# A change to a kernel

A Trainium2 kernel in Tile. Each change is traced through the code before it is run; then its result is given, and at the end why.

## The inputs

From the reference program:

~~~python
D_MODEL = 1024
BATCH = 1
SEQ = 256
DEPTH = 2
N_A_LAYERS = DEPTH // 2
N_B_LAYERS = DEPTH - N_A_LAYERS
N_DENSE = (DEPTH + 1) // 2
N_MOE = DEPTH // 2
RWKV_HEAD = 64
RWKV_HEADS = D_MODEL // RWKV_HEAD
DECAY_LORA = 64
AAA_LORA = 64
GATE_LORA = 160
LNX_EPS = 64e-5
ATTN_HEAD = 64
GROUP_HEADS = 8
DILATED_GROUPS = ((128, 1), (512, 4), (2048, 16))
N_GROUPS = len(DILATED_GROUPS)
Q_WIDTH = N_GROUPS * GROUP_HEADS * ATTN_HEAD
ATTN_OUT = GROUP_HEADS * ATTN_HEAD
Q_BLOCK = 128
ROPE_THETA = 10000.0
D_FF = 2816
N_EXPERTS = 8
TOP_K = 2
D_FF_EXPERT = 3584
MOE_BLOCK = 256
DEEPNORM_ALPHA = (2 * DEPTH) ** 0.25
DEEPNORM_BETA = (8 * DEPTH) ** -0.25
LN_EPS = 1e-5
SUB_MOD = DEPTH * 2 * 3 * D_MODEL
ADA_WIDTH = SUB_MOD + 2 * D_MODEL
kernel_name = 'yoco_rwkv7_dilated_attn_moe'
~~~

The reference program's inputs, by name, type and shape:

~~~text
x: float32 [1, 256, 1024]
c: float32 [1, 1024]
ada_w: float32 [1024, 14336]
ada_b: float32 [14336]
ln_g: float32 [2, 2, 1024]
ln_b: float32 [2, 2, 1024]
rw_mu: float32 [1, 6, 1024]
rw_w_rkv: float32 [1, 1024, 3072]
rw_w0: float32 [1, 1024]
rw_w1: float32 [1, 1024, 64]
rw_w2: float32 [1, 64, 1024]
rw_a0: float32 [1, 1024]
rw_a1: float32 [1, 1024, 64]
rw_a2: float32 [1, 64, 1024]
rw_g1: float32 [1, 1024, 160]
rw_g2: float32 [1, 160, 1024]
rw_k_k: float32 [1, 1024]
rw_k_a: float32 [1, 1024]
rw_r_k: float32 [1, 16, 64]
rw_lnx_g: float32 [1, 1024]
rw_lnx_b: float32 [1, 1024]
rw_w_out: float32 [1, 1024, 1024]
kv_w: float32 [1024, 3072]
attn_w_q: float32 [1, 1024, 1536]
attn_w_o: float32 [1, 512, 1024]
ffn_w_gu: float32 [1, 1024, 5632]
ffn_w_down: float32 [1, 2816, 1024]
moe_router: float32 [1, 1024, 8]
moe_w_gu: float32 [1, 8, 1024, 7168]
moe_w_down: float32 [1, 8, 3584, 1024]
~~~

## The kernel

This version passes the check below. Parts that the changes do not touch are left out, as marked.

~~~python
import math
from contextlib import ExitStack
import numpy as np
import concourse.bass as bass
import concourse.tile as tile
from concourse import mybir
from concourse._compat import with_exitstack
import concourse._compat as _compat
def _warn_once_fixed(msg, *args, **kwargs):
    pass
_compat.warn_once_per_call_stack = _warn_once_fixed
try:
# ... lines 13 to 21 left out
OP = mybir.AluOpType
# ... lines 23 to 73 left out
        sl = slice(tt * 128, tt * 128 + 128)
# ... lines 75 to 78 left out
def tile_kernel(ctx: ExitStack, tc: tile.TileContext, cst_d, att_d, x, c, ada_w, ada_b, ln_g, ln_b, mu, w_rkv,
# ... lines 80 to 106 left out
    class Engine:
        def __init__(self, real, nm):
            self.real, self.nm = real, nm
        def cost(self, op, o, w, start):
# ... lines 111 to 139 left out
            if self.nm == "SC":
                return 55 + n * 0.82 + (0 if op == "copy" else 80)
# ... lines 142 to 165 left out
    V, SC, GP, PE = Engine(nc.vector, "V"), Engine(nc.scalar, "SC"), Engine(nc.gpsimd, "GP"), Engine(nc.tensor, "PE")
# ... lines 167 to 171 left out
    ps_pool = [ps_stack.enter_context(tc.tile_pool(name="ps", bufs=1, space=PSUM))]
# ... lines 173 to 176 left out
    def mmt(j=None, shape=(128, 512)):
        if j is None:
# ... lines 179 to 190 left out
    rawr = ctx.enter_context(tc.tile_pool(name="rawr", bufs=2, reuse_waits="tile"))
    rawa = ctx.enter_context(tc.tile_pool(name="rawa", bufs=2, reuse_waits="tile"))
# ... lines 193 to 199 left out
        return [ringed(("raw", j, i), 1, pool.tile([128, shape[1] // h, shape[2]], F32, name="raw", tag=tag))
                for i in range(h)]
# ... lines 202 to 238 left out
    ps = pst((128, 120))
# ... lines 240 to 246 left out
    ps = pst((128, 112))
# ... lines 248 to 251 left out
        V.tensor_scalar(v_, v_, 1.0, None, op0=OP.add)
# ... lines 253 to 256 left out
    def ada_end(idx, ps):
        yield SC, ps
        row = adap.tile([128, 256], F32, name="row")
        SC.copy(row, ps[:, 0:256])
# ... lines 261 to 269 left out
    def ada_pe(idx, get_raw, get_ps, n):
        rws, ps = [], None
        for q in range(8):
            while len(rws) < min(q + RAWA, 8):
                rws.append(get_raw(idx, len(rws)))
            if ps is None:
# ... lines 276 to 279 left out
            for c0 in range(0, 256, n):
                yield PE, rws[q]
                for g in range(4):
                    PE.matmul(ps[g * 32:g * 32 + 32, c0:c0 + n], cs_act[:, q:q + 1].to_broadcast([128, 32]),
# ... lines 284 to 288 left out
        ps = get_ps()
# ... lines 290 to 294 left out
        return ringed("rawr", 2, rawr.tile([128, kk, n], F32, name="raw", tag="raw"))
    def ada_raw(idx, q):
        rw = ringed("rawa", RAWA, rawa.tile([128, 1, D], F32, name="rawa", tag="raw"))[:, 0]
        load(rw, ada_w[q * 128:(q + 1) * 128, idx * D:(idx + 1) * D])
        return rw
    def ada_task(idx):
# ... lines 301 to 313 left out
        for _ in ada_sum(idx, acc, pst):
# ... lines 315 to 352 left out
    def bcast_steps(idx, o, get_ps):
        for hf in range(2):
            yield PE, mods[idx]
            ps = get_ps()
            for i in range(4):
                k = hf * 4 + i
                PE.matmul(ps[:, i * 128:(i + 1) * 128], mods[idx][:, k:k + 1].to_broadcast([128, 128]), ident,
                          start=True, stop=True)
            yield SC, ps
            SC.copy(o[:, hf * 512:(hf + 1) * 512], ps)
    def bcast_mod(idx, pool):
        bg_until(idx)
        o = pool.tile([128, D], F32, name="gate1", bufs=1)
        for _ in bcast_steps(idx, o, pst):
# ... lines 367 to 369 left out
    def split(raw, kk, n, every=0):
# ... lines 371 to 374 left out
        SC.copy(hi, raw)
        cnt[0] += 1
        e = GP if cnt[0] <= gp_to[0] else V
        e.tensor_tensor(lo, raw, hi.bitcast(F32), op=OP.subtract)
        return hi, lo
    def mm3(ps, lh, ll, rh, rl, start, stop):
        PE.matmul(ps, lh, rh, start=start, stop=False)
        PE.matmul(ps, lh, rl, start=False, stop=False)
        PE.matmul(ps, ll, rh, start=False, stop=stop)
# ... lines 384 to 400 left out
    def proj2(xh, xl, w, K, n0, n, first=False, mid=()):
        pss = [mmt() for _ in range(2)]
# ... lines 403 to 407 left out
        for k, hi, lo in wstream(w, K, n0, n):
            mm(0, k, hi, lo)
            if first:
# ... lines 411 to 419 left out
    def proj_wide(xh, xl, w, K, last=4, stream=None, mid=(), late=None):
        pss = [[mmt() for _ in range(2)] for _ in range(2)]
# ... lines 422 to 443 left out
    def ln_rsqrt(var):
# ... lines 445 to 448 left out
        V.tensor_scalar(i, v.bitcast(I32), 1, None, op0=OP.logical_shift_right)
        yield V, i
        V.tensor_scalar(y.bitcast(I32), i, -1.0, float(0x5f3759df - (1 << 22) + (1 << 30)), op0=OP.mult, op1=OP.add)
        for _ in range(3):
# ... lines 453 to 457 left out
    def pn_norm(t, yps, gate1, u, sc=()):
        st = small.tile([128, 2, 6], F32, name="bnst", bufs=2)
        for hf in range(2):
# ... lines 461 to 466 left out
            V.bn_stats(st[:, hf], u[:, csl])
        mv = small.tile([128, 2], F32, name="bnmv", bufs=2)
        yield V, st
        V.bn_aggr(mv, st)
# ... lines 471 to 483 left out
    def pn_mod(t, u, mods, get_ps, get_tmp):
        for hf in range(2):
# ... lines 486 to 490 left out
            for A, B, sink in mods:
                tmp = get_tmp(hf)
                for i in range(4):
# ... lines 494 to 496 left out
                    if e is V:
# ... lines 498 to 506 left out
    def hl_sink(hi, lo):
        def sink(t, hf, tmp):
            sl = slice(t * 128, (t + 1) * 128)
            yield SC, tmp
            SC.copy(hi[:, hf * 4:hf * 4 + 4, sl], tmp)
# ... lines 512 to 520 left out
        V.tensor_tensor(B, B, sh, op=OP.add)
# ... lines 522 to 524 left out
    up = rw_stack.enter_context(tc.tile_pool(name="up", bufs=2, reuse_waits="tile"))
    a_stack = ExitStack()
    ap_ = a_stack.enter_context(tc.tile_pool(name="ap", bufs=1, reuse_waits="tile"))
    cst2 = up.tile([128, CW - 384], F32, name="cst2", bufs=1)
# ... lines 529 to 535 left out
    zero = up.tile([1, 256], mybir.dt.bfloat16, name="zero", tag="L0t34", bufs=1)
    GP.memset(zero, 0.0)
    xload = [up.tile([128, D], F32, name=f"xload{t}", tag=f"ksb{t}", bufs=1) for t in range(2)]
# ... lines 539 to 546 left out
    for idx in range(2):
        for _ in ada_pe(idx, raw0, pst, 256):
# ... lines 549 to 552 left out
    for t in range(2):
        for hf in range(2):
# ... lines 555 to 558 left out
            SC.copy(hT[:, hf * 4:hf * 4 + 4, t * 128:(t + 1) * 128], ps)
# ... lines 560 to 566 left out
    vtmp = up.tile([128, 2, 2, S], F32, name="vtmp", tag="g2t", bufs=1)
# ... lines 568 to 574 left out
        for j, (kind, c_, i, q) in enumerate(parts):
# ... lines 576 to 598 left out
    def splitter():
        for j, (kind, c_, i, q) in enumerate(parts):
# ... lines 601 to 608 left out
            SC.copy(hi, rw)
# ... lines 610 to 623 left out
    def vtile():
        vn[0] = (vn[0] + 1) % 8
        return ringed(("v", vn[0]), 1, up.tile([128, S], F32, name="vbuf", tag=vtags[vn[0]], bufs=1))
    def kvar_task():
        for k in range(8):
# ... lines 629 to 635 left out
            SC.copy(xh, v)
# ... lines 637 to 640 left out
    def k_task():
# ... lines 642 to 653 left out
        for t in range(2):
            o = up.tile([128, D], F32, name=f"ksb{t}", tag=f"ksb{t}", bufs=1)
            for cg in range(2):
                yield (SC if cg else V), kps[t][cg]
                (SC.copy if cg else V.tensor_copy)(o[:, cg * 512:(cg + 1) * 512], kps[t][cg])
            ksb.append(o)
    def rvvar_task(i):
        xh, xl = xv[i]
        for k in range(8):
# ... lines 663 to 665 left out
            GP.tensor_tensor(v, xxT[:, k], muT[:, i, k:k + 1].to_broadcast([128, S]), op=OP.mult)
            GP.tensor_tensor(v, v, hT[:, k], op=OP.add)
            yield SC, vtmp[i // 2]
            SC.copy(xh[:, k], v)
# ... lines 670 to 672 left out
    lw1 = up.tile([128, 8, 64], F32, name="lw1", tag="L0BKn", bufs=1)
    la1 = up.tile([128, 8, 64], F32, name="la1", tag="L1BKn", bufs=1)
    lg1 = [up.tile([128, 4, 160], F32, name="lg1", tag=f"L{j}SM", bufs=1) for j in range(2)]
    w2t = up.tile([128, D], F32, name="w2t", bufs=1)
    a2t = up.tile([65, D], F32, name="a2t", bufs=1)
    lw = up.tile([128, S], F32, name="lw", bufs=1)
    la = up.tile([65, S], F32, name="la", bufs=1)
    lga = up.tile([128, S], F32, name="lga", bufs=1)
# ... lines 681 to 684 left out
    def lora_task():
        psw, psa, psg, psg2 = (ringed(("ps", j), 1, ps_pool[0].tile([128, S], F32, name="psb", tag=f"psb{j}"))
                               for j in range(4))
# ... lines 688 to 704 left out
        SC.copy(la[0:64], psa)
# ... lines 706 to 711 left out
        g2t.append(up.tile([128, D], F32, name="g2t", tag="g2t", bufs=1))
        SY.dma_start(g2t[0], g2[0, 0:128])
    LANES = 4
    ST, ST_n = {}, {}
    rows, rsb, vsb, done = {}, {}, {}, {}
    yg = []
    def row_tiles(c_):
        csl = slice(c_ * 256, (c_ + 1) * 256)
        o = []
        for nm, src, n in (("kk", k_k[0], 2), ("ka", k_a[0], 2), ("rk", r_k.rearrange("l h n -> l (h n)")[0], 1),
                           ("lg", lnx_g[0], 2), ("lb", lnx_b[0], 2)):
            o.append(ringed(("row", nm), n, up.tile([128, 256], F32, name=f"row_{nm}", bufs=n)))
# ... lines 724 to 727 left out
    def halves(fn):
        fn(slice(0, 64), 0)
        fn(slice(64, 128), 1)
    def bc4(ap, sl=slice(0, 128)):
        return ap[sl].unsqueeze(1).to_broadcast([sl.stop - sl.start, 4, 64])
    def rep(ap):
        return ap.unsqueeze(2).to_broadcast([128, 4, 64])
    def unit(i, lane):
        c_, t = divmod(i, 2)
# ... lines 737 to 744 left out
        def lt(nm, tag, shape=(128, 256)):
            return ringed((lane, tag), 1, up.tile(list(shape), F32, name=f"{nm}_{i}", tag=f"L{lane}{tag}", bufs=1))
        def lps(shape):
            return ringed(("ps", lane), 1, ps_pool[0].tile(list(shape), F32, name="psb", tag=f"psb{lane}"))
        def l4(nm, tag):
            return lt(nm, tag, (128, 4, 64))
        def mm64(ps, lh, rh):
            for h in range(4):
                for ch in range(2):
                    sl = slice(ch * 64, ch * 64 + 64)
                    PE.matmul(ps[sl, h], lh(sl, ch, h), rh(sl, ch, h), start=True, stop=True)
        def newton(v, nm):
            i_ = lt(nm + "i", "n0", (128, 4)).bitcast(I32)
            y = lt(nm + "y", "n1", (128, 4))
            a = lt(nm + "a", "n2", (128, 4))
# ... lines 760 to 774 left out
        z = lps((128, 2, 256))
        PE.matmul(z[:, 0], lw[0:65, tsl], w2t[0:65, csl], start=True, stop=True)
        PE.matmul(z[:, 1], la[:, tsl], a2t[:, csl], start=True, stop=True)
        kQ = lt("kQ", "t34", (128, 2, 256))
        kkr = kQ[:, 0]
        yield GP, k_
        GP.tensor_tensor(kkr, k_, bkk, op=OP.mult)
        yield SC, z
        sg = lt("sg", "t0")
        SC.activation(sg, z[:, 0], AF.Tanh, scale=0.5)
        ta = lt("ta", "t1")
        SC.activation(ta, z[:, 1], AF.Tanh, scale=0.5)
        yield PE, sg
        cs = lps((128, 256))
        PE.matmul(cs, triI, sg, start=True, stop=True)
        yield V, ta
        k2 = lt("k2", "t6")
        V.scalar_tensor_tensor(k2, ta, -1.0, bka, op0=OP.add, op1=OP.mult)
        yield SC, cs
        P = lt("P", "t2")
        SC.activation(P, cs, AF.Exp, scale=-0.5 * KAPPA, bias=biasP)
        Q = kQ[:, 1]
        SC.activation(Q, cs, AF.Exp, scale=0.5 * KAPPA, bias=biasQ)
        yield V, cs
        V.tensor_tensor(sg, cs, sg, op=OP.subtract)
        yield V, k2
        V.scalar_tensor_tensor(k2, k2, 2.0, k_, op0=OP.add, op1=OP.mult)
        yield SC, sg
        SC.activation(sg, sg, AF.Exp, scale=-0.5 * KAPPA, bias=biasE)
        yield SC, kkr
        sq = lt("sq", "t5")
        SC.activation(sq, kkr, AF.Square)
        yield PE, P
        pcp = lps((128, 2, 2))
        for h in range(4):
            hs = slice((h % 2) * 64, (h % 2) * 64 + 64)
            PE.matmul(pcp[hs, h // 2], P[:, h * 64:(h + 1) * 64], sel, start=True, stop=True)
        yield V, sq
        ss = lt("ss", "s0", (128, 4))
        V.reduce_sum(ss, h4(sq), axis=AX.X)
        yield SC, pcp
        PC = lt("PC", "s1", (128, 2, 2))
        SC.copy(PC, pcp)
# ... lines 818 to 821 left out
        V.tensor_tensor(h4(kkr), h4(kkr), rep(rn), op=OP.mult)
# ... lines 823 to 826 left out
        V.tensor_tensor(kkr, kkr, Q, op=OP.mult)
# ... lines 828 to 831 left out
        V.tensor_tensor(R, r_, P, op=OP.mult)
        yield GP, r_
        rk = lt("rk", "t5")
        GP.tensor_tensor(rk, r_, brk, op=OP.mult)
        done[0, c_] = done.get((0, c_), 0) + 1
        yield PE, A, R
        ART = lt("ART", "ART", (128, 2, 2, 2, 64))
        ps = lps((128, 2, 2, 2, 64))
# ... lines 840 to 843 left out
        BKn = lt("BKn", "BKn", (128, 2, 256))
        halves(lambda sl, ch: V.scalar_tensor_tensor(BKn[sl, ch], ta[sl], 1.0, kkr[sl], op0=OP.add, op1=OP.mult))
        yield V, k2, Q
        V.tensor_tensor(BKn[64:128, 0], k2[0:64], Q[0:64], op=OP.mult)
        V.tensor_tensor(BKn[0:64, 1], k2[64:128], Q[64:128], op=OP.mult)
        yield SC, ps
        for a in range(2):
            SC.copy(ART[:, :, :, a, :], ps[:, a])
        yield PE, BKn
        BKT = lt("BKT", "BS", (128, 2, 2, 128))
        ps = lps((128, 2, 2, 128))
        for p in range(2):
            for ch in range(2):
                PE.transpose(ps[:, p, ch], BKn[:, ch, p * 128:(p + 1) * 128], ident)
        yield SC, ps
        SC.copy(BKT, ps)
        SM = lt("SM", "SM", (128, 2, 4, 128))
        for par in range(2):
            sl = slice(par * 64, par * 64 + 64)
            yield PE, BKT, ART
            ps = lps((128, 2, 2, 128))
            for ch in range(2):
                for pr in range(2):
                    PE.matmul(ps[:, ch, pr], BKT[sl, pr, ch, :], ART[sl, pr, ch].rearrange("q a t -> q (a t)"),
                              start=True, stop=True)
            for ch in range(2):
                yield V, ps
                V.tensor_tensor(SM[:, ch, par::2, :], ps[:, ch], smask.unsqueeze(1).to_broadcast([128, 2, 128]),
                                op=OP.mult)
        yield GP, k2, rk
        GP.tensor_tensor(rk, rk, k2, op=OP.mult)
        def tr32(E):
            T = l4("T", "t2")
            V.transpose(T.rearrange("p h n -> p (h n)"), E.rearrange("p h n -> p (h n)"))
            return T
        E = l4("E", "t0")
        yield V, SM
        halves(lambda sl, ch: V.tensor_tensor(E[sl], SM[sl, ch, :, 0:64], bc4(lmT1, sl), op=OP.mult))
        yield V, E
        V.tensor_tensor(E, E, bc4(i64), op=OP.add)
        yield V, E
        T = tr32(E)
        for b in (2, 4, 8, 16):
            yield PE, SM, T
            ps = lps((128, 4, 64))
            mm64(ps, lambda sl, ch, h: SM[sl, ch, h, 0:64], lambda sl, ch, h: T[sl, h])
            yield SC, ps
            X = l4("X", "t1")
            SC.copy(X, ps)
            yield PE, X
            ps = lps((128, 4, 64))
            mm64(ps, lambda sl, ch, h: X[sl, h], lambda sl, ch, h: E[sl, h])
            yield V, ps
            V.copy_predicated(E, bc4(lmT[b].bitcast(mybir.dt.uint32)), ps)
            yield V, E
            T = tr32(E)
        yield PE, T
        X = l4("X", "t1")
        ps = lps((128, 4, 32))
        for h in range(4):
            for ch in range(2):
                s0, s1 = slice(ch * 64, ch * 64 + 32), slice(ch * 64 + 32, ch * 64 + 64)
                PE.matmul(ps[s1, h], SM[s0, ch, h, 32:64], T[s0, h, 0:32], start=True, stop=True,
                          tile_position=(ch * 64, ch * 64 + 32))
        yield SC, ps
        for ch in range(2):
            s1 = slice(ch * 64 + 32, ch * 64 + 64)
            SC.copy(X[s1, :, 0:32], ps[s1])
        yield PE, X
        ps = lps((128, 4, 32))
        for h in range(4):
            for ch in range(2):
                s0, s1 = slice(ch * 64, ch * 64 + 32), slice(ch * 64 + 32, ch * 64 + 64)
                PE.matmul(ps[s0, h], X[s1, h, 0:32], E[s1, h, 32:64], start=True, stop=True,
                          tile_position=(ch * 64 + 32, ch * 64))
        yield V, ps
        for ch in range(2):
            s0 = slice(ch * 64, ch * 64 + 32)
            V.tensor_copy(E[s0, :, 32:64], ps[s0])
        yield V, rk
        bon = lt("bon", "s2", (128, 4))
        V.reduce_sum(bon, h4(rk), axis=AX.X)
        V.tensor_scalar(bon, bon, 0.5, None, op0=OP.mult)
        yield lambda: (c_, t) in vsb
        v_ = vsb[c_, t]
        yield SC, v_
        SV = lt("SV", "BS", (128, 2, 256))
        SC.copy(SV[64:128, 0], v_[0:64])
        SC.copy(SV[0:64, 1], v_[64:128])
        yield GP,
        GP.memset(SV[0:64, 0], 0.0)
# ... lines 935 to 956 stand in the diff
                PE.matmul(ps[sl, h], E[sl, h], U[sl, h], start=True, stop=True)
            yield SC, ps
# ... lines 959 to 992 stand in the diff
        GP.tensor_tensor(v_, v_, blb, op=OP.add)
        yield V, Y
        sm = lt("ysum", "s0", (128, 4))
        V.reduce_sum(sm, Y, axis=AX.X)
        yield V, sm
        V.tensor_scalar(sm, sm, -1.0 / 64.0, None, op0=OP.mult)
        yield V, sm
        V.tensor_tensor(Y, Y, rep(sm), op=OP.add)
        yield SC, Y
        yf = Y.rearrange("p h n -> p (h n)")
        sq = lt("ysq", "t1")
        SC.activation(sq, yf, AF.Square)
        yield V, sq
        ss = lt("yss", "s0", (128, 4))
        V.reduce_sum(ss, h4(sq), axis=AX.X)
        yield V, ss
        V.tensor_scalar(ss, ss, 1.0 / 64.0, LNX_EPS, op0=OP.mult, op1=OP.add)
        rn = yield from newton(ss, "yn")
        yield V, rn
        V.tensor_tensor(Y, Y, rep(rn), op=OP.mult)
        yield GP, Y
        GP.tensor_tensor(yf, yf, blg, op=OP.mult)
        yield V, yf, v_
        V.tensor_tensor(yf, yf, v_, op=OP.add)
        done[2, c_] = done.get((2, c_), 0) + 1
        yield PE, lga
        gps = lps((128, 256))
        PE.matmul(gps, lga[:, tsl], g2t[0][:, csl], start=True, stop=False)
        PE.matmul(gps, lgb[:, tsl], w2t[96:128, csl], start=False, stop=True, tile_position=(96, 0))
        yield V, yf, gps
        V.tensor_tensor(yf, yf, gps, op=OP.mult)
        yield lambda: yg
        yield PE, yf
        ps = lps((128, 2, 128))
        for p in range(2):
            PE.transpose(ps[:, p], yf[:, p * 128:(p + 1) * 128], ident)
        yield SC, ps
        SC.copy(yg[0][:, ksl, tsl], ps)
        yield V, ps, yg[0]
        V.tensor_tensor(yg[1][:, ksl, tsl], ps, yg[0][:, ksl, tsl].bitcast(F32), op=OP.subtract)
        done["y", c_] = done.get(("y", c_), 0) + 1
    def rv_task():
        yield lambda: len(ksb) == 2
        for j, (kind, c_, i, q) in enumerate(parts):
            if kind != "rv":
                continue
            xh, xl = xv[i]
            yield lambda: j in fed
            hi, lo = fed[j]
            if q == 0:
                ps = [mmt(t)[:, 0:256] for t in range(2)]
            yield lambda: xvn[i] > q * 4 + 3
            yield PE, hi, lo, xl, ps[0], ps[1]
            for k in range(4):
                kk = q * 4 + k
                for t in range(2):
                    tsl = slice(t * 128, (t + 1) * 128)
                    mm3(ps[t], xh[:, kk, tsl], xl[:, kk, tsl], hi[:, k], lo[:, k], kk == 0, kk == 7)
            nused[0] = j + 1
            if q == 1:
                yield lambda: c_ < 2 or done.get((i, c_ - 2), 0) == 2
                for t in range(2):
                    yield SC, ps[t]
                    o = up.tile([128, 256], F32, name=f"{'r' if i == 0 else 'v'}sb{t}", bufs=2)
                    SC.copy(o, ps[t])
                    (rsb if i == 0 else vsb)[c_, t] = o
    def yg_task():
        yield lambda: len(vsb) >= 2
        yg.append(ap_.tile([128, 8, S], F32R, name="ygh", tag="hT"))
        yg.append(ap_.tile([128, 8, S], F32R, name="ygl", tag="xxT"))
    ops_, wo_n = [], [0, 0]
    pre, un = {}, []
    def wo_task():
        yield lambda: len(vsb) == 8 and "gate" in pre
        ops_.extend([mmt(t * 2 + hf) for hf in range(2)] for t in range(2))
        for k, t, hfs in [(k, t, (0, 1)) for k in range(6) for t in range(2)] + [
                (k, t, (hf,)) for t in range(2) for hf in range(2) for k in (6, 7)]:
            yield lambda: 24 + k in fed
            hi, lo = fed[24 + k]
            yield lambda: done.get(("y", k // 2), 0) > t
# ... lines 1073 to 1080 left out
    def pre_task():
# ... lines 1082 to 1084 left out
        for nm, tag, src in (("gb", "ksb0", ln_g), ("bb", "ksb1", ln_b)):
            pre[nm] = up.tile([128, D], F32, name=nm, tag=tag, bufs=1)
# ... lines 1087 to 1091 left out
        o = up.tile([128, D], F32, name="gate1", tag="L0SM", bufs=1)
# ... lines 1093 to 1095 left out
    def pn_task(t):
# ... lines 1097 to 1102 left out
        tmp = up.tile([128, 2, 4, 128], F32, name="modtmp", tag=("w2t", "g2t")[t], bufs=1)
# ... lines 1104 to 1107 left out
                          lambda hf: ringed(("ps", lanes[hf]), 1, ps_pool[0].tile([128, 4, 128], F32, name="psb",
                                                                                  tag=f"psb{lanes[hf]}")),
# ... lines 1110 to 1117 left out
            rw = raw_get(2, 512) if q < 2 else ringed("rawa", RAWA, rawa.tile([128, 2, 512], F32, name="rawa", tag="raw"))
            load(rw, f_gu[0, q * 256:(q + 1) * 256, 0:512].rearrange("(k p) n -> p k n", p=128))
            f0raw.append(rw)
    def f0_split_task():
        for q, ready in enumerate((lambda: done.get(("y", 2), 0) == 2 and done.get((0, 3), 0) == 2,
# ... lines 1123 to 1126 left out
            for i, w in enumerate(("whi", "wlo")):
                if q < 2:
                    o.append(up.tile([128, 2, 512], F32R, name=w, tag=(("L1SM", "a2t"), ("L2SM", "L3SM"))[q][i], bufs=1))
                else:
                    o.append(ringed(w, 2, whl.tile([128, 2, 512], F32R, name=w, tag=w)))
            SC.copy(o[0], f0raw[q])
# ... lines 1133 to 1137 left out
        sl = slice(t * 128, (t + 1) * 128)
# ... lines 1139 to 1146 left out
    def spin(others, n_units=0, idle=None, ahead=()):
# ... lines 1148 to 1151 left out
        while True:
# ... lines 1153 to 1159 left out
            for k_, (order, g, need) in tasks.items():
# ... lines 1161 to 1163 left out
                if need is None or callable(need):
# ... lines 1165 to 1168 left out
                if best is None or (at, order) < best[0]:
                    best = ((at, order), k_)
            for k_ in [k_ for k_, v in tasks.items() if v[2] is None]:
# ... lines 1172 to 1175 left out
            if best is None:
# ... lines 1177 to 1182 left out
    def keep_clock(at):
# ... lines 1184 to 1186 left out
        ps = None
        for _ in range(40):
            while past and past[0][0] < clk["PE"] - TICK:
                past.pop(0)
            n = sum(v for _, v in past)
            if not (clk["PE"] + DUM < at or clk["PE"] + GAP < at and n < TH or n < FORCE and _ < 2 and not tail):
                return
            ps = ps or (mmt(3, (128, 256)) if not tail else ringed(("ps", lane_of[5]), 1, ps_pool[0].tile(
                [128, 256], F32, name="psb", tag=f"psb{lane_of[5]}")))
# ... lines 1196 to 1201 left out
        def get(self, shape=None):
            j = min(self.free, key=lambda j: used.get(self.last.get(j), 0.0))
            self.free.remove(j)
            t_ = self.make(j, shape)
            if self.key != "rawp":
                ringed((self.key, j), 1, t_)
            self.last[j] = (t_[-1] if self.key == "rawp" else t_).tensor.name
            return j, t_
# ... lines 1210 to 1229 left out
    ps_pool.append(ctx.enter_context(tc.tile_pool(name="ps2", bufs=1, space=PSUM)))
# ... lines 1231 to 1249 left out
    def f_tr(t, j, nb, s_):
        ps = pst((128, 4, 128))
        for i in range(nb):
            PE.transpose(ps[:, i], s_[:, i * 128:(i + 1) * 128], ident)
        sl = slice(t * 128, (t + 1) * 128)
        SC.copy(fh[:, j * 4:j * 4 + nb, sl], ps[:, :nb])
# ... lines 1256 to 1308 left out
    hss = Slots("hs", 4, lambda j, shape: tpl.tile([128, 768], F32, name="hs", tag=qtags[j]))
# ... lines 1310 to 1329 left out
    def mod2_task(t, q):
        A, B = (Aq, Bq) if q else (Akv, Bkv)
        sl = slice(t * 128, (t + 1) * 128)
        for hf in range(2):
            yield lambda: (t, hf) in psT and tmps.ok()
            j, ps, _ = psT[t, hf]
            jt, tmp = tmps.get()
            for i in range(4):
# ... lines 1338 to 1340 left out
                if e is V:
# ... lines 1342 to 1349 left out
            SC.copy(hi, tmp)
# ... lines 1351 to 1370 left out
    def wsplit_task():
        for p in range(2 * NR + 4):
# ... lines 1373 to 1383 left out
            SC.copy(hi, src)
# ... lines 1385 to 1390 left out
    def pj_task():
        for n, (kind, g) in enumerate(PJ):
            yield lambda: banks.ok(2)
            bk = [banks.get((128, 512)) for _ in range(2)]
# ... lines 1395 to 1408 left out
    def rope_task(n, t):
        kind, g = PJ[n]
        yield lambda: (n, t) in pss and ras.ok() and rbs.ok()
        jb, ps = pss[n, t]
# ... lines 1413 to 1416 left out
        V.tensor_tensor(ra, p8, cosb[t].unsqueeze(1).to_broadcast([128, 8, 64]), op=OP.mult)
        yield V, ps
        V.tensor_tensor(rb[:, :, 0:32], p8[:, :, 32:64], sinb[t][:, 0:32].unsqueeze(1).to_broadcast([128, 8, 32]),
                        op=OP.mult)
        yield V, ps
        V.tensor_tensor(rb[:, :, 32:64], p8[:, :, 0:32], sinb[t][:, 32:64].unsqueeze(1).to_broadcast([128, 8, 32]),
# ... lines 1423 to 1425 left out
        GP.tensor_tensor(ra, ra, rb, op=OP.add)
        rbs.put(jr)
        yield lambda: banks.ok()
        j, ps = banks.get((128, 4, 128))
# ... lines 1430 to 1436 left out
        (SC.copy if e is SC else V.tensor_copy)(kqT[g][:, int(kind == "q"), :, t * 128:(t + 1) * 128], ps)
        banks.put(j)
        ropes[t] = ropes.get(t, 0) + 1
    def vv_task(n, t):
# ... lines 1441 to 1444 left out
        j, ps = pss[n, t]
        yield SC, ps
        SC.copy(vv[g][:, t], ps)
# ... lines 1448 to 1450 left out
    turn = {"hs": 0, "et": 0}
# ... lines 1452 to 1460 left out
    def head_task(b, h):
        nk = 128 * (b + 1)
        w, nb = 3 * nk, 3 * (b + 1)
        pr, odd = divmod(h, 2)
        rows_ = slice(odd * 64, odd * 64 + 64)
        yield lambda: n_res[0] == 2 and all(ropes.get(t, 0) == 6 for t in range(b + 1)) and (b == 1 or not odd or (b, pr) in hs_of)
        pl = yield from place(hss, "hs", hs_of, b, h)
        s_ = pl[1][:, odd * w * (1 - b):]
        for g0, gs in (((0, (0, 1, 2)),) if b == 0 else ((0, (0, 1)), (2, (2,)))):
# ... lines 1470 to 1472 left out
            for i, g in enumerate(gs):
                PE.matmul(ps[:, i * nk:(i + 1) * nk], kqT[g][rows_, 1, pr, b * 128:(b + 1) * 128],
                          kqT[g][rows_, 0, pr, 0:nk], start=True, stop=True)
# ... lines 1476 to 1490 left out
        e.tensor_tensor(s_[:, :w], s_[:, :w], rl.to_broadcast([128, w]), op=OP.mult)
        pe_ = yield from place(ets_, "et", et_of, b, h)
        i1 = odd * nb * (1 - b)
        for i0 in range(0, nb, 4):
# ... lines 1495 to 1502 left out
            (SC.copy if e is SC else V.tensor_copy)(pe_[1][:, i1 + i0:i1 + i0 + n], ps[:, :n])
# ... lines 1504 to 1509 left out
    def pv_task(b, pr):
        nb = 3 * (b + 1)
        yield lambda: (b, 2 * pr) in etdone and (b, 2 * pr + 1) in etdone and (
# ... lines 1513 to 1515 left out
        ps = po[b][1]
        et = [et_of[b, pr if b == 0 else 2 * pr + h] for h in range(2)]
        yield PE, et[0][1], et[1][1]
        PE.matmul(ps[:, pr], zero[:, 0:128], zero[:, 0:128], start=True, stop=False)
        for j in range(nb):
            g, kt = divmod(j, b + 1)
            for h in range(2):
                PE.matmul(ps[h * 64:h * 64 + 64, pr], vv[g][:, kt, (pr * 2 + h) * 64:(pr * 2 + h + 1) * 64],
# ... lines 1524 to 1528 left out
    lps, pre3 = {}, {}
    def pre3_task():
# ... lines 1531 to 1534 left out
        jb = [banks.get() for _ in range(2)]
        todo = [b_[1] for b_ in jb]
        yield from bcast_steps(8, o, lambda: todo.pop(0))
        for j, _ in jb:
# ... lines 1539 to 1543 left out
    def out_task(t):
        yield lambda: pvn.get(t, 0) == 4
        jp, ps = po[t]
# ... lines 1547 to 1549 left out
        SC.copy(oh, ps)
        yield V, ps, oh
        V.tensor_tensor(ol, ps, oh.bitcast(F32), op=OP.subtract)
        banks.put(jp)
        yield lambda: banks.ok(2) and 2 * NR + 3 in wfed
        bk = [banks.get((128, 512)) for _ in range(2)]
# ... lines 1556 to 1566 left out
            xtra.extend(ep[0].tile([128, 1024], F32, name="raw", tag=tag, bufs=2) for tag in ("xeh", "xel"))
        u = pn.tile([128, D], F32, name="u", bufs=2)
        yield from pn_norm(t, [b_[1] for b_ in bk], pre3["gate"], u)
        for j, _ in bk:
# ... lines 1571 to 1583 left out
        for hf in range(2):
# ... lines 1585 to 1588 left out
            for i in range(4):
# ... lines 1590 to 1592 left out
                if e is V:
# ... lines 1594 to 1598 left out
            if t not in lps:
                yield lambda: banks.ok()
                lps[t] = banks.get((128, 512))
            yield PE, tmp
            for i in range(4):
                k = hf * 4 + i
                PE.matmul(lps[t][1][:, 0:8], tmp[:, i], rt[:, k], start=k == 0, stop=k == 7)
        L, M = lps[t][1][:, 0:8], route["M"]
        nt = lambda nm, w=8: pn.tile([128, w], F32, name=nm, bufs=2)
        m1, c_, o1, L2, m2 = nt("m1", 1), nt("cnd"), route["oh1"][:, t], nt("L2"), nt("m2", 1)
        ix = nt("ix", 1)
        yield V, lps[t][1]
        V.reduce_max(m1, L, axis=AX.X)
# ... lines 1612 to 1614 left out
        V.tensor_reduce(ix, c_, axis=AX.X, op=OP.min)
        yield V, ix
        V.tensor_scalar(o1, c_, ix, None, op0=OP.is_equal)
        yield V, o1
        V.scalar_tensor_tensor(L2, o1, -3.0e38, L, op0=OP.mult, op1=OP.add)
        banks.put(lps[t][0])
        yield V, L2
        V.reduce_max(m2, L2, axis=AX.X)
        c_, ix = nt("cnd"), nt("ix", 1)
# ... lines 1624 to 1626 left out
        V.tensor_reduce(ix, c_, axis=AX.X, op=OP.min)
# ... lines 1628 to 1632 left out
        V.tensor_tensor(e2, m2, m1, op=OP.subtract)
# ... lines 1634 to 1636 left out
        V.tensor_scalar(w1_, e2, 1.0, None, op0=OP.add)
        V.reciprocal(w1_, w1_)
        yield 200, V, w1_
        V.tensor_tensor(e2, e2, w1_, op=OP.mult)
        c_ = nt("cnd")
        V.tensor_tensor(c_, M[:, t], o1, op=OP.subtract)
        yield 200, V, c_
        V.tensor_scalar(c_, c_, e2, None, op0=OP.mult)
# ... lines 1645 to 1651 left out
    def hn_task(t, hf):
        yield lambda: mdn.get(t, 0) > hf and banks.ok()
        jt, tmp, _ = mdt[t, hf]
        j, ps = banks.get((128, 4, 128))
# ... lines 1656 to 1661 left out
        (SC.copy if e is SC else V.tensor_copy)(hn[0][:, t, hf * 512:(hf + 1) * 512],
# ... lines 1663 to 1667 left out
    class Expert:
        def __init__(self, gu, dn, rcol, wcol, first):
            self.gu, self.dn, self.rcol, self.wcol, self.first = gu, dn, rcol, wcol, first
# ... lines 1671 to 1677 left out
        def slots_t(self, ps):
# ... lines 1679 to 1681 left out
            SC.copy(self.PT, ps)
# ... lines 1683 to 1687 left out
        def disp_out(self, hf, ps):
            sl = slice(hf * 4, hf * 4 + 4)
            SC.copy(self.xh[:, sl], ps)
# ... lines 1691 to 1711 left out
        def up(self, j, mid):
# ... lines 1713 to 1715 left out
        def tr(self):
# ... lines 1717 to 1721 left out
            SC.copy(self.ah, ps)
# ... lines 1723 to 1735 left out
        def fin(self, last):
# ... lines 1737 to 1739 left out
            for hf in range(2):
# ... lines 1741 to 1745 left out
                SC.copy(self.yh[:, csl], y)
                V.tensor_tensor(self.yl[:, csl], y, self.yh[:, csl].bitcast(F32), op=OP.subtract)
        def back(self, t):
            for hf in range(2):
# ... lines 1750 to 1756 left out
                if self.first:
# ... lines 1758 to 1772 left out
        j, ps = banks.get((128, 512))
# ... lines 1774 to 1798 left out
        j, ps = banks.get((128, 2, 128))
# ... lines 1800 to 1851 left out
    with tc.manual_schedule(engines={mybir.EngineType.PE, mybir.EngineType.DVE, mybir.EngineType.Activation,
                                     mybir.EngineType.Pool}):
        spin([(0, pn2_task(0)), (1, pn2_task(1))] + [(2 + 2 * t + q, mod2_task(t, q)) for t in range(2) for q in range(2)]
# ... lines 1855 to 1857 left out
             + [(30 + b * 4 + pr, pv_task(b, pr)) for b in range(2) for pr in range(4)]
# ... lines 1859 to 1866 left out
    def run_experts(exps, hook=None):
        prev = old = None
        if exps[0].xh is None:
            for n in range(3):
                exps[0].part(n)
        for i, e in enumerate(exps):
            for j in range(7):
# ... lines 1874 to 1883 left out
                if not nxt and j == 6:
                    e.up(j, mu_)
# ... lines 1886 to 1891 left out
                if nxt or j < 6:
                    e.up(j, mu_)
# ... lines 1894 to 1900 left out
    def moe_hook():
        late["gate"] = bcast_mod(11, pn)
        late["ln"] = ln_rows(1, 1)
        for t in range(2):
            GP.tensor_tensor(macc[t], macc[t], late["gate"], op=OP.mult)
            GP.tensor_tensor(xres[0][:, t], xres[0][:, t], alpha.to_broadcast([128, D]), op=OP.mult)
            GP.tensor_tensor(macc[t], macc[t], xres[0][:, t], op=OP.add)
    def once(pool, tag, bufs=1):
        return lambda shape: pool.tile(list(shape), F32, name="raw", tag=tag, bufs=bufs)
# ... lines 1910 to 1932 left out
    for t in range(2):
        st = small.tile([128, 2, 6], F32, name="bnst", bufs=2)
        for hf in range(2):
            V.bn_stats(st[:, hf], macc[t][:, hf * 512:(hf + 1) * 512])
        mvs.append(small.tile([128, 2], F32, name="bnmv", bufs=2))
        V.bn_aggr(mvs[t], st)
# ... lines 1939 to 1976 left out
~~~

## The check

Each version is built for the chip and then run in the instruction-level simulator with its race detector on. The run must end, and the outputs must be finite and agree with the reference within bounds. A version can fail by a data race, a semaphore race, a deadlock, NaN or inf, wrong values, a read of memory that it has not written, or a refusal by the build. The simulator fills memory that was never written with NaN and refuses most reads of bytes that still belong to an earlier tile. Tile gives a tile its slot at its first write; tiles of one tag take their slots in the order in which the code first writes them, while other ready work may be reordered; a deadlock over slots is found when the kernel is built.

## Change 1, to the kernel above

~~~diff
--- before.py
+++ after.py
@@ -935,22 +935,32 @@
         GP.memset(SV[64:128, 1], 0.0)
         U = l4("U", "t6")
         Y = l4("Y", "t5")
+        pcm = lt("pcm", "t34", (128, 2, 2, 128))
+        yield GP, PC
+        GP.memset(pcm.rearrange("p c r n -> p (c r n)"), 0.0)
+        halves(lambda sl, par: GP.tensor_copy(
+            pcm[sl, :, :, par * 64:par * 64 + 64],
+            PC[sl].rearrange("p r c -> p c r").unsqueeze(3).to_broadcast([64, 2, 2, 64])))
+        def with_state(ps, sl, ch, a, st):
+            for pr in range(2):
+                PE.matmul(ps[sl, 2 * pr:2 * pr + 2].rearrange("p h n -> p (h n)"), ART[:, pr, ch, a], st[:, pr],
+                          start=False, stop=pr == 1)
         for ch in range(2):
             sl = slice(ch * 64, ch * 64 + 64)
-            yield lambda: ST_n.get(c_, 0) >= t * 2 + ch
-            st = ST.get(c_)
-            for par in range(2):
-                hs = slice(par * 64, par * 64 + 64)
-                yield PE, SV
-                ps = lps((128, 2, 64))
-                for pr in range(2):
-                    h = pr * 2 + par
-                    PE.matmul(ps[sl, pr], SM[:, ch, h, 0:64], SV[:, ch, h * 64:(h + 1) * 64], start=True,
-                              stop=st is None)
-                    if st is not None:
-                        PE.matmul(ps[sl, pr], ART[hs, pr, ch, 0], st[hs, pr], start=False, stop=True)
-                yield SC, ps
-                SC.copy(U[sl, par::2], ps[sl])
+            first = t == 0 and ch == 0
+            yield PE, SV
+            ps = lps((128, 4, 64))
+            for h in range(4):
+                PE.matmul(ps[sl, h], SM[:, ch, h, 0:64], SV[:, ch, h * 64:(h + 1) * 64], start=h == 0,
+                          stop=first and h == 3)
+            st = None
+            if not first:
+                yield lambda: ST_n.get(c_, 0) >= t * 2 + ch
+                st = ST[c_]
+                yield PE, st
+                with_state(ps, sl, ch, 0, st)
+            yield SC, ps
+            SC.copy(U[sl], ps[sl])
             yield PE, U
             ps = lps((128, 4, 64))
             for h in range(4):
@@ -959,34 +969,27 @@
             SC.copy(h4(SV[sl, ch]), ps[sl])
             if not (t == 1 and ch == 1):
                 yield PE, SV
-                ps2 = lps((128, 2, 64))
-                for h in range(4):
-                    pr, hs = h // 2, slice((h % 2) * 64, (h % 2) * 64 + 64)
-                    PE.matmul(ps2[hs, pr], BKn[:, ch, h * 64:(h + 1) * 64], SV[:, ch, h * 64:(h + 1) * 64],
-                              start=True, stop=True)
+                ps2 = lps((128, 2, 128))
+                for pr in range(2):
+                    prs = slice(pr * 128, (pr + 1) * 128)
+                    PE.matmul(ps2[:, pr], BKn[:, ch, prs], SV[:, ch, prs], start=True, stop=True)
                 yield V, ps2
-                sn = up.tile([128, 2, 64], F32, name=f"ST{c_ % 2}_{ch}", bufs=1)
-                pcb = PC[:, :, ch:ch + 1].to_broadcast([128, 2, 64])
-                if st is None:
-                    V.tensor_tensor(sn, ps2, pcb, op=OP.mult)
-                else:
+                sn = lt(f"ST{ch}", ("t1", "t2")[ch], (128, 2, 128))
+                if st is not None:
                     V.tensor_tensor(sn, ps2, st, op=OP.add)
                     yield V, sn
-                    V.tensor_tensor(sn, sn, pcb, op=OP.mult)
+                V.tensor_tensor(sn, ps2 if st is None else sn, pcm[:, ch], op=OP.mult)
                 ST[c_] = sn
                 ST_n[c_] = t * 2 + ch + 1
-            for par in range(2):
-                hs = slice(par * 64, par * 64 + 64)
-                yield PE, SV
-                ps = lps((128, 2, 64))
-                for pr in range(2):
-                    h = pr * 2 + par
-                    PE.matmul(ps[sl, pr], SM[:, ch, h, 64:128], SV[:, ch, h * 64:(h + 1) * 64], start=True,
-                              stop=st is None)
-                    if st is not None:
-                        PE.matmul(ps[sl, pr], ART[hs, pr, ch, 1], st[hs, pr], start=False, stop=True)
-                yield SC, ps
-                SC.copy(Y[sl, par::2], ps[sl])
+            yield PE, SV
+            ps = lps((128, 4, 64))
+            for h in range(4):
+                PE.matmul(ps[sl, h], SM[:, ch, h, 64:128], SV[:, ch, h * 64:(h + 1) * 64], start=h == 0,
+                          stop=first and h == 3)
+            if not first:
+                with_state(ps, sl, ch, 1, st)
+            yield SC, ps
+            SC.copy(Y[sl], ps[sl])
         yield GP, v_, bon
         GP.tensor_tensor(h4(v_), h4(v_), rep(bon), op=OP.mult)
         yield GP, v_
~~~

### Trace

1. Hunks, in order.
 - (a) New `pcm`, tag `L{lane}t34`, shape (128,2,2,128), filled by a GP memset and two GP copies from `PC`. New helper `with_state`.
 - (b) U phase: two (128,2,64) PSUM tiles become one (128,4,64) tile in `psb{lane}`. `start` is set only at h==0, the state term contracts over 128 rows, and the `ST_n` wait moves after the first matmuls.
 - (c) State: `ps2` becomes (128,2,128) from two full matmuls. `sn` moves from tags `ST{c_%2}_{ch}` to lane tags `t1` and `t2`, and is multiplied by `pcm[:, ch]`.
 - (d) Y phase: same regrouping as (b), with `with_state(..., 1, st)`.

2. Does `pcm` fit and may it take `t34`? `kQ = lt("kQ", "t34", (128, 2, 256))` is 512 fp32 per partition, and `pcm` is 2*2*128 = 512. The last printed uses of `kkr` and `Q` are the `BKn` writes (`kkr[sl]`, `Q[0:64]`, `Q[64:128]`), all issued before `pcm` is first written. No later printed line of `unit` touches `kQ` or `t34`. Several lines between 818 and 831 are left out, but they precede the `BKn` writes. The slot is handed over by the tile release, which follows those readers.

3. Is `pcm` right and fully written? The memset covers p (c r n). `halves` calls (0:64, 0) and (64:128, 1). In trip par=0, rows 0-63 and columns 0:64 receive `PC[p, r, c]` permuted to (c, r) and broadcast to [64,2,2,64]; the destination `pcm[sl, :, :, 0:64]` is [64,2,2,64]. In trip par=1, rows 64-127 and columns 64:128 follow. `PC` is (r, c) because `pcp[hs, h // 2]` receives the two columns of `sel`; the removed `PC[:, :, ch:ch+1]` read it that way. Thus `pcm[:, ch]` is a block-diagonal [128,2,128] mask times decay.

4. Are the GP operations legal and ordered? `PC` is an SBUF tile, a copy of `pcp`, so GpSimd touches no PSUM. The Trainium skill page on GPSIMD warns that a Pool instruction that reads partitions a different core wrote in the preceding Pool instruction can read stale bytes. Here memset and copy hit the same partitions, hence the same core, and Tile adds the dependency for overlapping writes as well. Each pattern has at most three free dimensions, with the partition in dim 0. The cost method's GP branch is left out and cannot be judged.

5. U phase, written bits. For ch=0, `sl` = 0:64, two quadrants. h=0 has `start=True`, which clears the bits of the bank on quadrants 0 and 1 and writes columns 0-63. h=1,2,3 have `start=False` onto clear bits, so each overwrites its 64 columns. Is this a lost or stale sum? The Trainium skill's PSUM page gives exactly this: one `first_mm` per bank × quadrant, later groups on disjoint columns finding clear bits. The tile is 4*64*4 = 1024 bytes, inside one 2 KiB bank. Then `with_state` adds on columns 0:128 (pr=0) and 128:256 (pr=1), where all bits are set. ch=1 uses 64:128, quadrants 2 and 3, with its own start. On the chip the missing `stop` on the pr=0 columns changes nothing: the same page says `last_mm` acts as 0x0.

6. Row tiles. The removed code split by `par` because `ART[hs...]` used row groups 0-63 and 64-127. Now `SM[:, ch, h, ...]`, `ART[:, pr, ch, a]` and `SV[:, ch, ...]` all have K=128, so no two row tiles write one bank. M is 64 and the output starts at partition 0 or 64, a legal column position.

7. Values of the state term. `ART[:, pr, ch, a]` is [128,64], with head 2pr in rows 0-63 and 2pr+1 in rows 64-127. `st[:, pr]` is [128,128]. Output columns 0-63 sum rows 0-63 against the even block plus rows 64-127 against zeros. The zeros hold only if the off-diagonal blocks of `sn` are zero. `ps2[:, pr]` does contain cross-head products, yet `V.tensor_tensor(sn, ps2 if st is None else sn, pcm[:, ch], op=OP.mult)` multiplies them by 0. `BKn` is written in all four half blocks and `SV` in all four too, so no NaN from unwritten bytes reaches that product. For st present, (ps2+st)*decay equals the old formula.

8. Operands on V: `ps2` with `st` or `pcm` is one PSUM input and one SBUF input. `sn` with `pcm` are both SBUF, starting at partition 0. All shapes are [128,2,128]. `ps2` is 1024 bytes, one bank, each matmul with K=M=N=128. Its second `start=True` clears the bits of pr=0 columns, but that group is already complete and its data stays.

9. State slots inside one unit. `t1` last held `X`, whose final reader is the second 32-row product; `t2` last held `T`, read for the first one. Both are issued before ch=0. t=0: ch=0 has `first` true, st None, `sn` goes to `t1`, `ST_n`=1. ch=1: the wait for >=1 is met, st is the `t1` tile, `sn` goes to `t2`, `ST_n`=2, and Y reads st in `t1`. Only afterwards does `sq = lt("ysq", "t1")` take `t1`. t=1: ch=0 needs >=2 and reads the other lane's `t2`, writing its own `t1`, `ST_n`=3. ch=1 reads that and makes no new state. Y keeps using the local `st`, not `ST[c_]`, so overwriting the dictionary does no harm.

10. Can the other lane's `t2` be replaced before unit (c_,1) reads it? The next unit on that lane writes `P` at `t2`. No printed condition ties that to unit (c_,1); `done[0, c_]` counts too early, and lines 737-743 are left out. In practice unit 0, after `ST_n`=2, must still run its Y matmuls, bonus, mean, variance, `newton`, gate, transposes and copies, and then the next unit runs z, Tanh and cs before P. Unit 1 needs only one SM group and then the state, and its three uses (U, `sn`, Y) come within a few yields. `spin` picks the ready step with the earliest time, so a lag that long is unlikely. This stays a risk of the host-side order, not a shown fault.

11. A PSUM tile is now held across `yield lambda: ST_n...`. Could another task take the bank? `psb{lane}` is the unit's own. `keep_clock` takes `psb{lane_of[5]}` only under `tail`, whose definition is left out. The wait is on a state from the preceding unit of the same c_, which needs nothing from the waiting lane, so no cycle arises. PE matmuls waiting on `st` are emitted only after `sn`.

12. U and Y copies: `SC.copy(U[sl], ps[sl])` and the same for Y cover all four heads of 64 rows. Both halves are written before full reads such as `reduce_sum(sm, Y)`. SBUF shrinks by the old ST tags.

13. Forecast: the printed arithmetic, flags and slots agree, and a pass is expected. The riskiest access is unit (c_,1) reading `t2` of its neighbour's lane; within a unit the order is closed by the unit's own code order, while across lanes it rests on the long tail of unit (c_,0). If that failed, a slot deadlock or stale read would come first.

Verdict before the run: it passes the check (chance of passing: 80 in 100).

### Result

The version deadlocked.

~~~text
DeadlockException: Deadlock detected!
Tile gb_3629 (needed by I-3630, InstDMACopy from kernel.py::101) is waiting for a slot of tag 'ksb0' of pool 'up' (bufs=1); all of that tag's slots are held by ksb0_595.
Tile bb_3631 (needed by I-3632, InstDMACopy from kernel.py::101) is waiting for a slot of tag 'ksb1' of pool 'up' (bufs=1); all of that tag's slots are held by ksb1_598.
Tile row_rk_2682 (needed by I-2683, InstDMACopy from kernel.py::101) is waiting for a slot of tag 'row_rk' (without tag= or offset=, a tile's tag is its name) of pool 'up' (bufs=1); all of that tag's slots are held by row_rk_2289.
Tile row_lb_2686 (needed by I-2687, InstDMACopy from kernel.py::101) is waiting for a slot of tag 'row_lb' (without tag= or offset=, a tile's tag is its name) of pool 'up' (bufs=2); all of that tag's slots are held by row_lb_2293, row_lb_501.
Tile row_lg_2684 (needed by I-2685, InstDMACopy from kernel.py::101) is waiting for a slot of tag 'row_lg' (without tag= or offset=, a tile's tag is its name) of pool 'up' (bufs=2); all of that tag's slots are held by row_lg_2291, row_lg_499.
Tile rawa_2883 (needed by I-2884, InstDMACopy from kernel.py::101) is waiting for a slot of tag 'raw' of pool 'rawa' (bufs=2); all of that tag's slots are held by rawa_2520, rawa_2766.
Tile P_6_2737 (needed by I-2738, InstActivation from kernel.py::164) is waiting for a slot of tag 'L2t2' of pool 'up' (bufs=1); all of that tag's slots are held by ST1_2_2363.
Tile raw_3828 (needed by I-3829, InstDMACopy from kernel.py::101) is waiting for a slot of tag 'raw' (without tag= or offset=, a tile's tag is its name) of pool 'rawr' (bufs=2); all of that tag's slots are held by raw_2605, raw_2735.
If the tiles on a line above must be live at the same time, raise bufs= for their tag or give some of them another tag.
  line 1976, in kernel: with tile.TileContext(nc) as tc:
~~~

## Trying a fix

Step 10 found this and judged it unlikely: P_6_2737 is its next unit's `P`, L2t2 its `t2`, and ST1_2_2363 the state that unit 3 must still read. That state needs a slot outside lane reuse; `t1` never crosses lanes and may stay.

~~~diff
--- before.py
+++ after.py
@@ -975,5 +975,6 @@
                     PE.matmul(ps2[:, pr], BKn[:, ch, prs], SV[:, ch, prs], start=True, stop=True)
                 yield V, ps2
-                sn = lt(f"ST{ch}", ("t1", "t2")[ch], (128, 2, 128))
+                sn = (up.tile([128, 2, 128], F32, name=f"ST{c_ % 2}_1", bufs=1) if ch
+                      else lt("ST0", "t1", (128, 2, 128)))
                 if st is not None:
                     V.tensor_tensor(sn, ps2, st, op=OP.add)
~~~

`P` no longer waits for another lane. A tag returns two pairs later, and `rv_task` likely delivers that `v_` only after `done[2, c_ - 2]` counts both old units, past their state reads. Two 1 KiB tags replace the four 512-byte tags that the change removed, so space is even. The hidden risk is `pcm`: its memset starts at partition 0 and one copy at 64, so different Q7 cores write the same rows and need a wait. Chance of passing: 80 in 100.

The patched version passed the check.

The pass bears out that the ch=1 state's place on `t2` was the fault. It also shows that the reuse of the new tag does not deadlock in this build; the reason given for that before the run rests on `parts`, which is left out. The patched version was not run on a chip. It cures the fault and gives back the SBUF that the change had saved on state tags, 2 KiB per partition. A yield before `P` that waits for the neighbour's last read of the state might also serve; it was not run.

## Why change 1 failed

The rule comes from the message and the slot rule under "The check": a bufs=1 tag passes to its next tile only after every reader of the current one. `ST_n` orders the writer of a state before its reader, not the reader before the tag's next writer. Before the change the tags `ST{c_ % 2}_{ch}` held the states, and no scratch tile such as `P` shared them. A slot wait alone is not a deadlock: the remaining reads of the state must in turn wait for work that cannot run before `P`, and the message does not list that part of the cycle.

On a chip. The build stops while the instructions are being ordered, so no program exists and nothing reaches a chip.

The trace in hindsight. Step 10 named the exact pair and then dismissed it: "a lag that long is unlikely". It assumed that unit 3 keeps pace with unit 2. The printed code sets no such bound: unit 3 has its own `yield lambda: (c_, t) in vsb` and its whole SM and E chain, while unit 2's tail has no printed wait for it.

Step 11's "so no cycle arises" concerns the PSUM bank and the producer of the state, and the message names no PSUM tile; it does not cover the SBUF slot. Step 13 rightly said that across lanes the order rests on the long tail of unit (c_,0), yet it forecast a pass. It named a slot deadlock correctly, but its alternative of a stale read was wrong: the slot is withheld until the readers finish, which gives a wait.

Step 4's "hence the same core" is false, though it did not cause this failure. The Q7 cores are counted from the operand's start partition, so the memset that starts at partition 0 and the copy that starts at partition 64 serve partitions 64-127 with different cores; the dependency that Tile adds orders them. The patched version leaves these lines as they were, and it passes.

To carry over. When a change moves a tile that another task reads onto a tag that other tiles use, find the tile that next needs its slot and look for a wait or a code order that puts the foreign reader's last use before that tile's first write; a likely schedule does not close the question.
